# Two-layer adaptive-norm trunk with retention, convolution, latent attention and gated feed-forward

A Trainium2 kernel in Tile, and a series of changes to it. Each change is traced through the code, then its result is given.

`run` passes over two layers; in each, an input projection, attention with retention, and then `mixer`, which applies the output projection, the normalisation, the gate and up products and the down projection. These projections and products run on TensorE in three passes over high and low float32r parts (`mm3`) and accumulate in PSUM tiles, while ScalarE, VectorE and GpSimd square, sum, scale and split the operands. `mixer` treats the 1152 columns as two halves in the order `HORDER`; `hidden` multiplies pairs of hidden tiles half by half and stores the results in the DRAM tiles `gd`, and `down` reads them back in the groups of `DOWN` and adds to an `x` reloaded from the DRAM tile `xd`. Python generators interleave loading and normalising with the products, so the order of `next` calls fixes the code order of reads and writes. The framework derives all semaphores from that code order and gives tiles of one tag a fixed number of slots, 32 for `S`, 12 for `W` and 8 for `T`.

## The inputs

The reference program's inputs, by name, type and shape:

~~~text
x_prompt: float32 [1, 128, 1024]
x_sample: float32 [1, 1024, 1024]
cache_ckv: float32 [1, 2, 128, 128]
cache_kpe: float32 [1, 2, 128, 32]
state_ret: float32 [1, 2, 2, 4, 64, 64]
c: float32 [1, 1024]
c_ctx: float32 [1024]
ada_w: float32 [2, 1024, 6144]
ada_b: float32 [2, 6144]
norm1_g: float32 [2, 1024]
norm2_g: float32 [2, 1024]
w_in: float32 [2, 1024, 2208]
q_norm_g: float32 [2, 256]
kv_norm_g: float32 [2, 128]
w_q_up: float32 [2, 256, 768]
w_kv_up: float32 [2, 128, 1024]
q_head_norm_g: float32 [2, 96]
k_head_norm_g: float32 [2, 96]
conv_w: float32 [2, 3, 256]
ret_decay_fwd: float32 [2, 4]
ret_decay_bwd: float32 [2, 4]
w_o: float32 [2, 1024, 1024]
w_ffn_gate: float32 [2, 1024, 2816]
w_ffn_up: float32 [2, 1024, 2816]
w_ffn_down: float32 [2, 2816, 1024]
~~~

## The kernel

This version passes the check below. Parts that the changes do not touch are left out, as marked.

~~~python
from contextlib import ExitStack
import concourse.bass as bass
import concourse.tile as tile
from concourse import mybir
from concourse._compat import with_exitstack
F32 = mybir.dt.float32
F32R = mybir.dt.float32r
AF = mybir.ActivationFunctionType
ALU = mybir.AluOpType
AX = mybir.AxisListType
P = 128
L = 2
KD = 8
T = 1152
CH = 384
ORDER = (1, 2, 0)
HW = 288
HORDER = (1, 0)
NTT = 9
NH = 8
HID = 22
NP = HID // 2
DOWN = ((4, 5, 6, 7, 8), (9, 10, 11, 12, 13), (14, 15, 16, 17), (18, 19, 20, 21, 2), (3, 0, 1))
CORD = (2, 1, 0)
EPS = 1e-6
SCALE = 96.0 ** -0.5
NS, NW = 32, 12
IN_FM = ["rk0", "rk1", "rq0", "rq1", "rg0", "rg1", "q0", "q1", "kv",
         "gc0", "xi0", "gb0", "gc1", "xi1", "gb1"]
MAGIC = 0x5F3759DF
CT, CM, CB, RX = 0.7, 1.4, 0.7, 0.5
RA, RB, LEAD = 1.3, 1.0, 14
def segs(c):
    if c == 0:
        return [(0, 128, 0), (128, 384, 1)]
    return [(c * CH, (c + 1) * CH, 1)]
def span(c):
    return (c * CH, CH) if isinstance(c, int) else c
def subs(w):
    return [min(o, w - P) for o in range(0, w, P)]
COLS = [[[(0, 64, 0, 0), (128, 352, 64, 1)], [(64, 128, 0, 0), (352, 576, 64, 1)]],
        [[(576, 864, 0, 1)], [(864, 1152, 0, 1)]]]
NSP = [[(0, 352), (352, 224)], [(576, 288), (864, 288)]]
class Net:
    def __init__(self, ctx, tc, a, o):
        self.tc, self.nc, self.a, self.o = tc, tc.nc, a, o
        pool = lambda n, **k: ctx.enter_context(tc.tile_pool(name=n, **k))
        self.cp = pool("const", bufs=1)
        self.sp = pool("slots", bufs=NS)
        self.wp = pool("weights", bufs=2)
        self.tp = pool("temps", bufs=8)
        self.mp = pool("small", bufs=2)
        self.pm = pool("ps_mm", bufs=3, space=bass.MemoryType.PSUM)
        self.px = pool("ps_ax", bufs=5, space=bass.MemoryType.PSUM)
        self.n = 0
        self.after = None
        self.fin = None
        self.ready = []
    def _nm(self, s):
        self.n += 1
        return f"{s}_{self.n}"
    def S(self, name, shape=(P, T), dt=F32):
        return self.sp.tile(list(shape), dt, tag="S", name=self._nm(name))
    def Tt(self, name, shape=(P, CH), dt=F32):
        return self.tp.tile(list(shape), dt, tag="T", name=self._nm(name))
    def sm(self, name, shape, dt=F32, bufs=2):
        return self.mp.tile(list(shape), dt, tag=name, name=self._nm(name), bufs=bufs)
    def C(self, name, shape, dt=F32):
        return self.cp.tile(list(shape), dt, tag=name, name=self._nm(name))
    def mm(self, shape=(P, CH)):
        return self.pm.tile(list(shape), F32, tag="mm", name=self._nm("mm"))
    def ax(self, shape=(P, 512)):
        return self.px.tile(list(shape), F32, tag="ax", name=self._nm("ax"))
    def order(self):
        q = []
        for l in range(L):
            q += [("in", l, i) for i in range(len(IN_FM))]
            q += [("woa", l, m) for m in range(8)] + [("wob", l, j) for j in range(2)]
            q += [("wo", l, m) for m in range(8)]
            q += [("dn", l, g, m) for g in list(range(len(DOWN))) + [len(DOWN) - 1] for m in range(KD)]
        self.queue = q
        self.qpos = 0
    def wsrc(self, key):
# ... lines 84 to 93 left out
        if k == "dn":
            n = len(DOWN[key[2]]) * P
            c = sum(map(len, DOWN[:key[2]])) * KD * P + key[3] * n
            return a["w_down"][l, :, c:c + n], n
        raise KeyError(key)
    def prep_next(self):
        if self.qpos >= len(self.queue):
            return
        key = self.queue[self.qpos]
        self.qpos += 1
        got = self.split(*self.wsrc(key))
        self.ready.append((key, got))
    def Wv(self, shape):
        n = 1
        for i in shape[1:]:
            n *= i
        names = "abc"[:len(shape) - 1]
        t = self.W()[:, :n]
        return t.rearrange(f"p ({' '.join(names)}) -> p {' '.join(names)}", **dict(zip(names[1:], shape[2:])))
    def split(self, src, n):
        raw = self.W()[:, :n]
        self.load(raw, src)
        if n <= 512:
            w = self.W(F32R)
            return self.hilo(raw, w[:, :n], w[:, 512:512 + n])
        return self.hilo(raw, self.W(F32R)[:, :n], self.W(F32R)[:, :n])
    def prep_unit(self, l, name, p, W):
        V = self.nc.vector
        t = lambda: self.Tt("r", (P, 512))
        a1, b1, a2, b2 = (t() for _ in range(4))
        for j, r in enumerate(((a1, b1), (a2, b2))):
            for i in range(2):
                self.load(r[i], self.a["w_" + name][l, 2 * p + j][:, 512 * i:512 * i + 512])
        yield
        def op(n, raw):
            w = self.W(F32R)
            W[n] = self.hilo(raw, w[:, 0:512], w[:, 512:1024])
# ... lines 131 to 148 left out
    def load(self, dst, src):
        if self.after is None:
            return self.nc.sync.dma_start(out=dst, in_=src)
        with self.tc.issue_after(self.after):
            return self.nc.sync.dma_start(out=dst, in_=src)
    def W(self, dt=F32):
        return self.wp.tile([P, 1024], dt, tag="W", name=self._nm("W"), bufs=NW)
    def hilo(self, raw, hi, lo):
        self.nc.scalar.copy(hi, raw)
        self.nc.gpsimd.tensor_tensor(lo, raw, hi.bitcast(F32), op=ALU.subtract)
        return hi, lo
    def get(self, key, ahead=1):
        while not self.ready or (len(self.ready) <= ahead and self.qpos < len(self.queue)):
            self.prep_next()
        k, got = self.ready.pop(0)
        assert k == key, (k, key)
        return got
    def mm3(self, ps, terms, first=True, last=True):
        n = len(terms)
        for i, (wh, wl, xh, xl) in enumerate(terms):
            self.nc.tensor.matmul(ps, wh, xh, start=first and i == 0, stop=False)
            self.nc.tensor.matmul(ps, wh, xl, start=False, stop=False)
            self.nc.tensor.matmul(ps, wl, xh, start=False, stop=last and i == n - 1)
    def rsq(self, ms, shape):
        V = self.nc.vector
# ... lines 174 to 181 left out
        return y
    def rms_sum(self, pc, sq, first, last, t0=0):
        pc = pc.rearrange("p a b -> p (a b)")
        ss = subs(sq.shape[1])
        for j, o in enumerate(ss):
            self.nc.tensor.matmul(pc, sq[:, o:o + P], self.unit[:, t0 + j, :pc.shape[1]],
                                  start=first and j == 0, stop=last and j == len(ss) - 1)
    def rms_bcast(self, pc, inv):
        return self.rms_rows(self.rms_rsq(pc, inv), pc.shape[2])
    def rms_rsq(self, pc, inv):
        n = pc.shape[1] * pc.shape[2]
        ms = self.sm("rsm", (P, n))
        self.nc.vector.tensor_scalar(ms, pc.rearrange("p a b -> p (a b)"), inv, EPS, ALU.mult, ALU.add)
        return self.rsq(ms, (P, n))
    def rms_rows(self, y, heads=1, width=CH):
        nc = self.nc
        R = self.ax()[:, :width]
        if heads == 1:
            for j, o in enumerate(subs(width)):
                nc.tensor.matmul(R[:, o:o + P], y[:, j:j + 1].to_broadcast([P, P]), self.ident,
                                 start=True, stop=True)
            return R
        w = P // heads
        for j in range(3):
            for e in range(heads):
                i = j * heads + e
                nc.tensor.matmul(R[e * w:(e + 1) * w, j * P:(j + 1) * P], y[:, i:i + 1].to_broadcast([P, w]),
                                 self.ident, start=True, stop=True)
        return R
    def consts(self):
        nc, a = self.nc, self.a
        self.ident = self.C("ident", (P, P))
        nc.sync.dma_start(out=self.ident, in_=a["ident"])
        self.ones = self.C("ones", (P, P))
        nc.gpsimd.memset(self.ones, 1.0)
# ... lines 217 to 224 left out
        self.vec = self.C("vec", (P, a["vecs"].shape[1]))
        nc.sync.dma_start(out=self.vec, in_=a["vecs"])
    def v(self, name, l):
        o, n = VEC[name]
        return self.vec[:, o + l * n:o + (l + 1) * n]
    def ada_start(self):
        nc = self.nc
        o, n = VEC["cond"]
        cond = self.vec[:, o:o + 16].rearrange("p (k i) -> p k i", i=2)
        self.sil = self.C("sil", (P, KD, 32))
        nc.gpsimd.memset(self.sil, 0.0)
        nc.scalar.activation(self.sil[:, :, 0:2], cond, AF.Silu)
        self.mod = [self.C(f"mod{l}", (P, 6, KD, 2)) for l in range(L)]
        self.ab = [self.C(f"ab{l}", (P, 2, KD, 2)) for l in range(L)]
    def ada_work(self, l, gs):
        nc = self.nc
        for g in gs:
            ps = self.ax()
            for k0 in range(0, KD, 2):
                ws = []
                for i in range(4):
                    w = self.W().rearrange("p (n m) -> p n m", n=2)
                    self.load(w, self.a["ada_w"][l, g, k0 + i // 2, :, 2 * (i % 2):2 * (i % 2) + 2, :])
                    ws.append(w)
                for _ in range(6):
                    yield
                for k in range(k0, k0 + 2):
                    for j in range(4):
                        nc.tensor.matmul(ps[32 * j:32 * j + 32, :], self.sil[:, k, :], ws[2 * (k - k0) + j // 2][:, j % 2],
                                         start=(k == 0), stop=(k == KD - 1))
                for _ in range(4):
                    yield
            self.ada_cols(l, g, ps)
            yield
    def ada_cols(self, l, g, ps):
# ... lines 260 to 262 left out
        o, _ = VEC["sel"]
        pc = self.ax((P, 4, 4, 2))
        for f in range(4):
            nc.tensor.matmul(pc[:, f].rearrange("p a b -> p (a b)"), rows[:, f * P:(f + 1) * P], self.vec[:, o:o + 8],
                             start=True, stop=True)
        mod = self.mod[l]
        ab = self.v("ada_b", l)[:, 16 * g:16 * g + 16].rearrange("p (n f) -> p f n", f=4)
# ... lines 270 to 276 left out
    def ada_half(self, e, ks):
        nc = self.nc
        ws = []
        for k in ks:
            w = self.S("aw", (P, 2, 512))
            i = self.load(w, self.a["ada_w"][0, 0, k, :, e::2, :])
            ws.append(w)
        self.after = i.ins
        return ws
    def ada_half_mm(self, ps, ws, ks=range(KD)):
        nc = self.nc
        for k in ks:
            for j in range(2):
                i = 32 * (2 * (k % 2) + j)
                nc.tensor.matmul(ps[i:i + 32, :], self.sil[:, k, :], ws[k][:, j], start=(k < 2), stop=(k >= KD - 2))
    def ada_half_cols(self, e, ps):
# ... lines 293 to 295 left out
        o, _ = VEC["sel2"]
        pc = self.ax((P, 4, 2, 2))
        for f in range(4):
            nc.tensor.matmul(pc[:, f].rearrange("p a b -> p (a b)"), rows[:, f * P:(f + 1) * P],
                             self.vec[:, o:o + 4], start=True, stop=True)
        mod = self.mod[0]
        hs = slice(4 * e, 4 * e + 4)
        ab = self.v("ada_b", 0)[:, 0:16].rearrange("p (j h f) -> p h f j", j=2, h=2)[:, e]
        nc.vector.tensor_tensor(mod[:, 0:2, hs].rearrange("p j f i -> p f j i"), pc,
                                ab.unsqueeze(3).to_broadcast([P, 4, 2, 2]), op=ALU.add)
        nc.vector.scalar_tensor_tensor(self.ab[0][:, 0, hs], mod[:, 1, hs], 1.0,
                                       self.v("norm1", 0)[:, hs].unsqueeze(2).to_broadcast([P, 4, 2]), ALU.add, ALU.mult)
    def tick(self, n=1):
        for _ in range(n):
            next(self.side, None)
    def norm_alloc(self, n=KD):
        hi = [self.S("hh", dt=F32R) for _ in range(n)]
        lo = [self.S("hl", dt=F32R) for _ in range(n)]
        return hi, lo
    def norm_sq(self, x, c, engs=None):
        out = []
        for _ in self.norm_sq_steps(x, c, out, engs):
            pass
        return out[0]
    def norm_sq_steps(self, x, c, out, engs=None):
        nc = self.nc
        t0, w = span(c)
        s = slice(t0, t0 + w)
        sqs = []
        for k in range(KD):
            t = self.Tt("sq", (P, w))
            nc.scalar.activation(t, x[k][:, s], AF.Square)
            if k < 2:
                sqs.append(t)
            else:
                (engs or (nc.vector, nc.gpsimd))[k % 2].tensor_tensor(sqs[k % 2], sqs[k % 2], t, op=ALU.add)
            if k == KD - 1:
                nc.vector.tensor_tensor(sqs[0], sqs[0], sqs[1], op=ALU.add)
                out.append(sqs[0])
            yield
    def norm_sum(self, sq):
        pc = self.ax((P, len(subs(sq.shape[1])), 1))
        self.rms_sum(pc, sq, True, True)
        return pc
    def norm_scale(self, sqs):
        return self.rms_bcast(self.norm_sum(sqs), 1.0 / 1024)
    def norm_rest(self, l, w, x, h, c, pc):
        self.norm_apply(l, w, x, h, c, self.rms_bcast(pc, 1.0 / 1024))
    def norm_apply(self, *args):
        for _ in self.norm_apply_steps(*args):
            pass
    def norm_apply_steps(self, l, w, x, h, c, y, ks=range(KD)):
        nc = self.nc
        s = slice(c * CH, (c + 1) * CH)
        for k in ks:
            t = self.Tt("xn")
            lo = h[1][k]
            for t0, t1, i in segs(c):
                A, B = self.ab[l][:, w, k, i:i + 1], self.mod[l][:, 3 * w, k, i:i + 1]
                r = slice(t0 - c * CH, t1 - c * CH)
                d = slice(t0, t1)
                nc.vector.scalar_tensor_tensor(t[:, r], x[k][:, d], A, y[:, r], ALU.mult, ALU.mult)
                nc.scalar.activation(h[0][k][:, d], t[:, r], AF.Identity, bias=B)
                if k % 2:
                    nc.scalar.activation(t[:, r], t[:, r], AF.Identity, bias=B)
                else:
                    nc.vector.scalar_tensor_tensor(lo[:, d], t[:, r], B, h[0][k][:, d].bitcast(F32), ALU.add, ALU.subtract)
            if k % 2:
                nc.gpsimd.tensor_tensor(lo[:, s], t, h[0][k][:, s].bitcast(F32), op=ALU.subtract)
            yield
    def fm(self, w, x, nk, c, ps, k0=0, k1=None):
        wh, wl = w
        s = slice(c * CH, (c + 1) * CH)
        k1 = nk if k1 is None else k1
        self.mm3(ps, [(wh[:, k * P:(k + 1) * P], wl[:, k * P:(k + 1) * P], x[0][k][:, s], x[1][k][:, s])
                      for k in range(k0, k1)], k0 == 0, k1 == nk)
    def decays(self, l):
        nc = self.nc
        x = self.v("decay", l)
        d = {k: self.sm("dc" + k, (P, 8), bufs=1) for k in "abcde"}
        A, B, Cc, Dd, E = (d[k] for k in "abcde")
        V = nc.vector
# ... lines 378 to 394 left out
        V.tensor_tensor(E, E, Cc, op=ALU.mult)
        lg = self.sm("lg", (P, 8), bufs=1)
        V.tensor_scalar(A, x, 0.0, None, ALU.min)
        V.scalar_tensor_tensor(lg, E, -2.0, A, ALU.mult, ALU.add)
        return lg
    def ret_tables(self, l):
        nc, a = self.nc, self.a
        lg = self.decays(l)
        tab = self.Wv((P, 5, P))
        nc.sync.dma_start(out=tab, in_=a["ret_tab"])
        dm = self.Wv((P, 4, P))
        t2 = self.Tt("dtmp", (P, 2, P))
# ... lines 407 to 412 left out
        for h in range(4):
            for d in range(2):
                nc.scalar.activation(qd[:, h, d, :], tab[:, 3 + d, :], AF.Exp,
                                     scale=lg[:, d * 4 + h:d * 4 + h + 1])
        kd = self.sm("kdec", (P, 4, 2), bufs=1)
        o, _ = VEC["kidx"]
        lgv = lg.rearrange("p (d h) -> p h d", d=2)
        nc.vector.tensor_tensor(kd, lgv, self.vec[:, o:o + 2].unsqueeze(1).to_broadcast([P, 4, 2]),
                                op=ALU.mult)
        nc.scalar.activation(kd, kd, AF.Exp)
        cd = self.sm("cdec", (P, 8), bufs=1)
        nc.scalar.activation(cd, lg, AF.Exp, scale=128.0)
        return dm, qd, kd, cd
    def retention(self, l, rq, rk, rv, rg, mix):
# ... lines 427 to 430 left out
        for p in range(2):
            nc.sync.dma_start(out=ss[p][0:64, 0], in_=st[l, 0, :, 2 * p:2 * p + 2, :])
            nc.sync.dma_start(out=ss[p][64:128, 7], in_=st[l, 1, :, 2 * p:2 * p + 2, :])
        yield
        for n in range(NTT):
            s = slice(n * P, (n + 1) * P)
            pt = self.ax((P, 4, 64))
            for p in range(2):
                nc.tensor.transpose(pt[:, 2 * p:2 * p + 2, :].rearrange("p a b -> p (a b)"), rk[p][:, s], self.ident)
            kd = self.Tt("kd", (P, 4, 2, 64))
            nc.vector.tensor_tensor(kd, pt.unsqueeze(2).to_broadcast([P, 4, 2, 64]),
                                    kdec.unsqueeze(3).to_broadcast([P, 4, 2, 64]), op=ALU.mult)
            pd = self.ax((P, 4, 64))
            for h in range(4):
                nc.tensor.matmul(pd[:, h, :], kd[:, h].rearrange("p a b -> p (a b)"),
                                 rv(n, h), start=True, stop=True)
            if n == 0:
                so = self.Tt("sto", (P, 4, 64))
                nc.scalar.copy(so, pd)
                nc.sync.dma_start(out=self.o["state"][l], in_=so)
            for p in range(2):
                if 0 < n < 8:
# ... lines 453 to 527 left out
    def in_start(self, l):
        nc, a = self.nc, self.a
        R = {}
# ... lines 531 to 558 left out
    def rk_tiles(self, l, R):
        i = len(R["rk"])
        if i < 2:
            R["rk"].append(self.S("rk"))
            R.setdefault("wrk", []).append(self.get(("in", l, i), ahead=1 - i))
    def rk_out(self, R, i, c, ps):
        self.nc.scalar.mul(R["rk"][i][:, c * CH:(c + 1) * CH], ps, 0.125)
    def tm_out(self, R, n, ps):
        nc = self.nc
        nc.scalar.copy(R["kpe"][:, n, :], ps[:, 0:32])
        for j in range(2):
            nc.vector.tensor_copy(R["rvt"][j][:, n, :], ps[:, 32 + j * P:32 + (j + 1) * P])
# ... lines 571 to 627 left out
        def step(n):
            for _ in range(n):
                while bg and next(bg[0], bg) is bg:
                    bg.pop(0)
# ... lines 632 to 701 left out
    def spill(self, t):
        d = self.tc.dram_tile([P, T], F32, name=self._nm("spill"))
        self.nc.sync.dma_start(out=d, in_=t)
        return d
    def _tm(self, ps, h, s, tw, ks=range(KD)):
        nc = self.nc
        for k in ks:
            th, tl = tw[k // 3][0][:, k % 3], tw[k // 3][1][:, k % 3]
            nc.tensor.matmul(ps, h[0][k][:, s], th, start=(k == 0), stop=False)
            nc.tensor.matmul(ps, h[0][k][:, s], tl, start=False, stop=False)
            nc.tensor.matmul(ps, h[1][k][:, s], th, start=False, stop=(k == KD - 1))
    def conv_u(self, gc, u, ps, c):
        cs = slice(c * CH, (c + 1) * CH)
        self.nc.vector.tensor_tensor(u[:, cs], gc[:, cs], ps, op=ALU.mult)
    def conv_y(self, l, j, u, y):
        nc = self.nc
        o, _ = VEC["conv"]
        w = [self.vec[:, o + l * 6 + t * 2 + j:o + l * 6 + t * 2 + j + 1] for t in range(3)]
        nc.scalar.activation(y, u, AF.Copy, scale=w[1])
        for a, b in ((0, P), (P, T)):
            nc.vector.scalar_tensor_tensor(y[:, a + 1:b], u[:, a:b - 1], w[0], y[:, a + 1:b], ALU.mult, ALU.add)
            nc.vector.scalar_tensor_tensor(y[:, a:b - 1], u[:, a + 1:b], w[2], y[:, a:b - 1], ALU.mult, ALU.add)
    def gain_split(self, ps, g, hi, lo):
        self.nc.scalar.activation(hi, ps, AF.Copy, scale=g)
        self.nc.vector.scalar_tensor_tensor(lo, ps, g, hi.bitcast(F32), ALU.mult, ALU.subtract)
    def lat_sum(self, ps, pc, first, last, t0, more=None):
        sq = self.Tt("lsq")
        self.nc.scalar.activation(sq, ps, AF.Square)
        if more is not None:
            self.nc.vector.tensor_tensor(sq, sq, more, op=ALU.add)
        self.rms_sum(pc, sq, first, last, t0)
# ... lines 733 to 761 left out
        def fold(dst, gg):
            for i in range(2):
                for half in range(2):
                    nc.vector.tensor_tensor(
                        dst[:, i, :, half * 16:half * 16 + 16], cs[:, i],
                        gg[:, half * 16:half * 16 + 16].unsqueeze(1).to_broadcast([P, 8, 16]), op=ALU.mult)
# ... lines 768 to 784 left out
    def rope(self, x, tab, out=None):
        nc = self.nc
        out = x if out is None else out
        sh = [P, 4, x.shape[2], 32]
        t1, t2 = self.Tt("rp1", sh), self.Tt("rp2", sh)
        nc.vector.tensor_tensor(t1, x, tab[:, 0].unsqueeze(2).to_broadcast(sh), op=ALU.mult)
        nc.vector.tensor_tensor(t2, x, tab[:, 1].unsqueeze(2).to_broadcast(sh), op=ALU.mult)
        nc.vector.tensor_tensor(out[:, :, :, 0:16], t1[:, :, :, 0:16], t2[:, :, :, 16:32], op=ALU.subtract)
        nc.vector.tensor_tensor(out[:, :, :, 16:32], t2[:, :, :, 0:16], t1[:, :, :, 16:32], op=ALU.add)
    def rope_steps(self, x, tab):
        V = self.nc.vector
# ... lines 796 to 803 left out
    def pair_weights(self, l, p, R):
        if ("w", p) not in R:
            raw = self.W()[:, :640]
            self.nc.sync.dma_start(out=raw, in_=self.a["w_qkv"][l, p])
            R["w", p] = self.S("qwh", (P, 640), F32R), self.S("qwl", (P, 640), F32R)
            self.hilo(raw, *R["w", p])
        return R["w", p]
    def pair_prep(self, l, p, R):
# ... lines 812 to 824 left out
        def tm(t, i):
            if i == 0:
                return pr[:, (0 if t is q else 2):(2 if t is q else 4), :]
            b = min((i - 1) // 4, 1)
            return t[b][:, i - 1 - 4 * b]
# ... lines 830 to 857 left out
        V, G = nc.vector, nc.gpsimd
# ... lines 859 to 886 left out
    def attn_tile(self, p, R):
        if ("attn", p) not in R:
            R["attn", p] = self.S("attn")
        return R["attn", p]
# ... lines 891 to 936 left out
    def gains(self, l):
        o, _ = VEC["ghead"]
        return self.vec[0:96, o + 2 * l:o + 2 * l + 1], self.vec[0:96, o + 2 * l + 1:o + 2 * l + 2]
# ... lines 940 to 1018 left out
    def finish(self):
        if self.fin is not None:
            self.fin()
        self.fin = None
# ... lines 1023 to 1041 left out
    def attention(self, l, R, x):
        mix = R["mix"]
        A = R["A"] = []
        self.pair_weights(l, 1, R)
        def heads():
            for h in range(1, NH):
                while h > 1 and ("ready", h // 2) not in R or h > self.head_lim:
                    yield 0
                yield from self.head_prep(l, h, R)
# ... lines 1051 to 1064 left out
        for h in range(NH):
# ... lines 1066 to 1069 left out
            if h == NH - 1:
                while len(self.ready) < 2:
                    self.prep_next()
            self.head_lim = h + 1
            for kt, _ in enumerate(self.head_main(l, h, R)):
                if kt == LEAD:
                    self.head_lim = h + 2
                acc[0] = min(acc[0] + RA, RA)
                acc[1] += RB if h < 6 else 0.5
                while acc[0] > 0:
                    w = next(hs, 0)
                    if w == 0:
                        acc[1] += acc[0] * RX
# ... lines 1083 to 1100 left out
    def mix_load(self, mix, js, A):
        for j in js:
            while mix[j] is None:
                yield
            raw = self.S("mr")
            self.nc.sync.dma_start(out=raw, in_=mix[j])
            A.append(self.mix_split(raw))
            yield
    def resid(self, x, m, ps, l, j, c):
        for t0, t1, i in segs(c):
            self.nc.vector.scalar_tensor_tensor(
                x[m][:, t0:t1], ps[:, t0 - c * CH:t1 - c * CH], self.mod[l][:, j, m, i:i + 1], x[m][:, t0:t1],
                ALU.mult, ALU.add)
    def w_o(self, l, R, x):
        A = R["A"]
        def group(ws, ts, H, m, c):
            ps = (self.ax if c else self.mm)((P, HW))
            s = slice(c * HW, (c + 1) * HW)
            self.mm3(ps, [(wh, wl, t[H][0][:, s], t[H][1][:, s]) for (wh, wl), t in zip(ws, ts)])
            self.resid_half(x, m, ps, l, 2, H, c)
        def rows(w, n):
            return [tuple(v[:, k * P:(k + 1) * P] for v in w) for k in range(n)]
        def first(H):
            for m in range(KD):
                w = self.get(("woa", l, m))
                for c in range(2):
                    group(rows(w, 6), A, H, m, c)
                    self.finish()
            for p in (2, 3):
                A.append(self.mix_split(R["attn", p]))
            ws = [self.get(("wob", l, j), ahead=1 - j) for j in range(2)]
            for m in range(KD):
                for c in range(2):
# ... lines 1134 to 1137 left out
        def other(H):
            for m in range(KD):
                w = self.get(("wo", l, m), ahead=1 if m < KD - 1 else 0)
                for c in range(2):
                    group(rows(w, 8), A, H, m, c)
                yield
        return lambda H: first(H) if H == HORDER[0] else other(H)
    def resid_half(self, x, m, ps, l, j, H, c):
        a = 2 * HW * H + HW * c
        cols = [(0, P, 0, 0), (P, HW, P, 1)] if a == 0 else [(a, a + HW, 0, 1)]
        for t0, t1, p0, i in cols:
            self.nc.vector.scalar_tensor_tensor(
                x[m][:, t0:t1], ps[:, p0:p0 + t1 - t0], self.mod[l][:, j, m, i:i + 1], x[m][:, t0:t1],
                ALU.mult, ALU.add)
    def boundary(self, tail, l, x, h, head):
# ... lines 1153 to 1157 left out
        for i, m in tail:
# ... lines 1159 to 1163 left out
            if m == 0:
                y = self.rms_rsq(self.norm_sum(sa[0]), inv)
            elif m == 1:
                na = self.norm_apply_steps(l, 0, x, h, a, self.rms_rows(y))
            else:
                next(na)
        for _ in na:
            pass
        yb = self.rms_rsq(self.norm_sum(sb[0]), inv)
        head(a, 0)
        yb = self.rms_rows(yb)
        head(a, 1)
        self.norm_apply(l, 0, x, h, b, yb)
        head(a, 2)
        yc = self.rms_rsq(self.norm_sum(sc[0]), inv)
        head(a, 3)
        yc = self.rms_rows(yc)
        head(b, 0)
        head(b, 1)
        self.norm_apply(l, 0, x, h, c, yc)
        head(b, 2)
        head(b, 3)
        for i in range(4):
            head(c, i)
    def half_sq(self, x, H, out):
        g = [self.norm_sq_steps(x, s, out) for s in NSP[H]]
        for _ in zip(*g):
            yield
    def half_rsq(self, H, sqs):
        out = []
        for n, sq in enumerate(sqs):
            y = self.rms_rsq(self.norm_sum(sq), 1.0 / 1024)
            k = self.sm(f"yh{H}{n}", (P, 3), bufs=1)
            self.nc.vector.tensor_copy(k[:, :y.shape[1]], y)
            out.append(k)
        return out
    def half_apply(self, l, x, H, ys, h):
        nc = self.nc
        R = [self.rms_rows(y, 1, w) for y, (_, w) in zip(ys, NSP[H])]
        ab, mod = self.ab[l][:, 1], self.mod[l][:, 3]
        for kp in range(4):
            b = self.S("hb", (P, 4, HW))
            for e in range(2):
                k = kp + 4 * e
                for c in range(2):
                    for t0, t1, p0, i in COLS[H][c]:
                        n = 0 if t1 <= NSP[H][1][0] else 1
                        o = t0 - NSP[H][n][0]
                        nc.vector.scalar_tensor_tensor(b[:, (1 - c, 2 + c)[e], p0:p0 + t1 - t0], x[k][:, t0:t1],
                                                       ab[:, k, i:i + 1], R[n][:, o:o + t1 - t0], ALU.mult, ALU.mult)
                v = b[:, 2 * e:2 * e + 2]
                for lo, hi, i in ((0, 64, 0), (64, HW, 1)) if H == 0 else ((0, HW, 1),):
                    nc.scalar.activation(v[:, :, lo:hi], v[:, :, lo:hi], AF.Identity, bias=mod[:, k, i:i + 1])
            t = self.S("ht", (P, 4, HW))
            B12, B11, B21, B22 = (b[:, i] for i in range(4))
            V = nc.vector
            V.tensor_tensor(t[:, 0], B12, B11, op=ALU.subtract)
            V.tensor_tensor(t[:, 1], B22, t[:, 0], op=ALU.subtract)
            V.tensor_tensor(t[:, 2], B22, B12, op=ALU.subtract)
            V.tensor_tensor(t[:, 3], B21, t[:, 1], op=ALU.subtract)
            th, tl = self.hilo(t, self.S("hth", (P, 4, HW), F32R), self.S("htl", (P, 4, HW), F32R))
            if kp % 2 == 0:
                X, Y, Z = (self.S(n, (P, 4, HW), F32R) for n in ("hx", "hy", "hz"))
                bh, bl = [(X, 0), (X, 1), (X, 2)], [(Y, 0), (Y, 1), (Y, 2)]
                cuts = [(1, 4, X[:, 0:3], Y[:, 0:3])]
            else:
                bh, bl = [(X, 3), (Z, 0), (Z, 1)], [(Y, 3), (Z, 2), (Z, 3)]
                cuts = [(1, 2, X[:, 3:4], Y[:, 3:4]), (2, 4, Z[:, 0:2], Z[:, 2:4])]
            for i0, i1, hi, lo in cuts:
                nc.scalar.copy(hi, b[:, i0:i1])
                V.tensor_tensor(lo, b[:, i0:i1], hi.bitcast(F32), op=ALU.subtract)
            ops = {f"T{i + 1}": (th[:, i], tl[:, i]) for i in range(4)}
            for n, (xh, ih), (xl, il) in zip(("B11", "B21", "B22"), bh, bl):
                ops[n] = (xh[:, ih], xl[:, il])
            h.append(ops)
            yield
    def gate_up(self, W, h, first=False):
# ... lines 1241 to 1246 left out
        def p1(ps):
            nc.scalar.copy(m1, ps)
        def p7(ps):
            add(t7, u2, ps)
            add(c22, t5, ps)
        todo = [("A11", "B11", p1), ("A12", "B21", lambda ps: add(c11, m1, ps)), ("S2", "T2", lambda ps: add(u2, m1, ps)),
                ("S1", "T1", lambda ps: add(t5, u2, ps)), ("S3", "T3", p7), ("S4", "B22", lambda ps: add(c12, t5, ps)),
                ("A22", "T4", lambda ps: add(c21, t7, ps))]
        n = 4 if first else 1
        for i0 in [0] + list(range(n, 7)):
            some = todo[i0:i0 + (n if i0 == 0 else 1)]
            ps = [(self.mm if (i0 + i) % 2 else self.ax)((P, HW)) for i in range(len(some))]
            for k in range(4):
                d = slice(k * P, (k + 1) * P)
                for p, (a, b, _) in zip(ps, some):
                    self.mm3(p, [(W[a][0][:, d], W[a][1][:, d], *h[k][b])], k == 0, k == 3)
            for p, (_, _, done) in zip(ps, some):
                done(p)
            for _ in some:
                yield None
        yield out
    def hidden(self, l, hs, units, prep, beside, gd):
        nc = self.nc
        prods = [(u, n) for u in range(len(units)) for n in ("gate", "up")]
        g = {}
        for i, (u, n) in enumerate(prods):
            p, halves = units[u]
            W, nxt = prep[i][0], prep[i + 1][1] if i + 1 < len(prods) else iter(())
            side = beside.get(u, iter(()))
            t = 0
            for _ in prep[i][1]:
                pass
            next(nxt, None)
            for H in halves:
                for o in self.gate_up(W, hs[H], i == 0):
                    if o is not None:
                        break
                    t += 1
                    if len(halves) == 1 or t not in (1, 3, 6, 8, 10, 12, 14):
                        next(nxt, None)
                    if t == 3 or u > 1:
                        next(side, None)
                if n == "gate":
                    nc.scalar.activation(o, o, AF.Silu)
                    g[H] = o
                    continue
                v = g.pop(H)
                for jj in range(2):
                    s = slice(2 * jj, 2 * jj + 2)
                    nc.vector.tensor_tensor(v[:, s], v[:, s], o[:, s], op=ALU.mult)
                if p not in gd:
                    gd[p] = self.tc.dram_tile([P, 2, T], F32, name=self._nm("gd"))
                if H == 0:
                    w = v.rearrange("p (j c) n -> p j c n", j=2)
                    for t0, n0, p0 in ((0, 64, 0), (128, 224, 64)):
                        for jj in range(2):
                            d = gd[p][:, jj, t0:t0 + 2 * n0].rearrange("p (c n) -> p c n", c=2)
                            nc.sync.dma_start(out=d, in_=w[:, jj, :, p0:p0 + n0])
                else:
                    nc.sync.dma_start(out=gd[p][:, :, 576:1152], in_=v.rearrange("p (j c) n -> p j (c n)", j=2))
            if n == "up" and beside.get(u + 1) is not side:
                for _ in side:
                    pass
            if i == len(prods) - 2:
                self.prep_next()
    def g_load(self, gd, tiles, out, chunks):
        nc = self.nc
        for t in tiles:
            raw = self.S("gr")
            nc.sync.dma_start(out=raw, in_=gd[t // 2][:, t % 2, :])
            hi, lo = self.S("gh", dt=F32R), self.S("gl", dt=F32R)
            out.append((hi, lo))
            for s in [slice(c * CH, (c + 1) * CH) for c in chunks] or [slice(0, T)]:
                nc.scalar.copy(hi[:, s], raw[:, s])
                nc.vector.tensor_tensor(lo[:, s], raw[:, s], hi[:, s].bitcast(F32), op=ALU.subtract)
            yield
    def down(self, l, x, xd, gd, first, out):
        g = first
        for gi in range(len(DOWN) - 1):
            nxt = []
            ld = self.g_load(gd, DOWN[gi + 1], nxt, ())
            for m in range(KD):
                w = self.get(("dn", l, gi, m))
                if gi == 0:
                    for k in range(m + 1 if m else 0, min(m + 2, KD)):
                        self.nc.sync.dma_start(out=x[k], in_=xd[:, k, :])
                for c in range(3):
                    self.down_mm(l, x, w, g, m, c)
                    if gi or m > 3:
                        self.tick(2)
                if gi or m > 1:
                    next(ld, None)
            for _ in ld:
                pass
            g = nxt
        def tail():
            for cs in (CORD[:1], CORD[1:]):
                for m in range(KD):
                    w = self.get(("dn", l, len(DOWN) - 1, m), ahead=1 if cs[0] == CORD[0] or m < KD - 2 else 0)
                    for c in cs:
                        self.down_mm(l, x, w, g, m, c)
                        if out is not None:
                            s = slice(c * CH, (c + 1) * CH)
                            self.nc.sync.dma_start(out=out[:, m, s], in_=x[m][:, s])
                    yield cs[0], m
        return tail()
    def down_mm(self, l, x, w, g, m, c):
        ps = self.mm()
        s = slice(c * CH, (c + 1) * CH)
        self.mm3(ps, [(w[0][:, j * P:(j + 1) * P], w[1][:, j * P:(j + 1) * P], hi[:, s], lo[:, s])
                      for j, (hi, lo) in enumerate(g)])
        self.resid(x, m, ps, l, 5, c)
    def mixer(self, l, x, o_tail):
        a, b = HORDER
        sa, sb = [], []
        for _ in zip(o_tail(a), self.half_sq(x, a, sa)):
            pass
        hs = {a: [], b: []}
        qb = self.half_sq(x, b, sb)
        units = [(0, (a,)), (1, (a,))] + [(p, (a, b)) for p in range(2, NP)] + [(0, (b,)), (1, (b,))]
        prep = []
        for p, _ in units:
            for n in ("gate", "up"):
                W = {}
                prep.append((W, self.prep_unit(l, n, p, W)))
        ga = None
        for m, _ in enumerate(o_tail(b)):
            next(prep[0][1], None)
            if m == 0:
                ya = self.half_rsq(a, sa)
                ga = self.half_apply(l, x, a, ya, hs[a])
            else:
                next(ga, None)
            next(qb)
        for _ in qb:
            pass
        yb = self.half_rsq(b, sb)
        xd = self.tc.dram_tile([P, KD, T], F32, name=self._nm("xmid"))
        for k in range(KD):
            self.nc.sync.dma_start(out=xd[:, k, :], in_=x[k])
        gd = {}
        late = self.half_apply(l, x, b, yb, hs[b])
        first = []
        ld = self.g_load(gd, DOWN[0], first, CORD)
        self.hidden(l, hs, units, prep, {0: late, 1: late, len(units) - 1: ld}, gd)
        x = [self.S("x") for _ in range(KD)]
        if l + 1 < L:
            self.side = self.ada_work(l + 1, range(3))
        return x, self.down(l, x, xd, gd, first, self.o["yT"] if l == L - 1 else None)
    def run(self):
        nc, a = self.nc, self.a
        self.order()
        self.consts()
        self.ada_start()
        x = [self.S("x") for _ in range(KD)]
        def load_x(c):
            s = slice(c * CH, (c + 1) * CH)
            for k in range(KD):
                self.load(x[k][:, s], a["xT"][:, k, s])
        load_x(ORDER[0])
        self.side = iter(())
        y = self.norm_scale(self.norm_sq(x, ORDER[0]))
        ya = self.S("ya", (P, CH))
        nc.scalar.copy(ya, y)
        w0 = self.ada_half(0, range(4))
        self.R = self.in_start(0)
        w0 += self.ada_half(0, range(4, KD))
        pm = self.ax()
        self.ada_half_mm(pm, w0)
        self.ada_half_cols(0, pm)
        tail = None
        spill = a["xT"]
        for l in range(L):
            if l == 0:
                self.side = self.ada_work(0, (1, 2))
            else:
                for _ in self.side:
                    pass
            R = self.R
# ... lines 1426 to 1428 left out
            else:
# ... lines 1430 to 1432 left out
                for k in range(KD):
                    nc.sync.dma_start(out=spill[:, k, :], in_=x[k])
            self.after = None
            self.in_proj(l, h, R, 2 if l == 0 else 0)
            for _ in self.side:
                pass
            self.attention(l, R, x)
            x = [self.S("x") for _ in range(KD)]
            for k in range(KD):
                nc.sync.dma_start(out=x[k], in_=spill[:, k, :])
            x, tail = self.mixer(l, x, self.w_o(l, R, x))
            if l + 1 < L:
# ... lines 1445 to 1447 left out
_W = [("norm1", 8, L), ("norm2", 8, L), ("q_norm", 2, L), ("kv_norm", 1, L), ("ghead", 2, L), ("grope", 64, L),
# ... lines 1449 to 1453 left out
NVEC = _o
@with_exitstack
def trunk(ctx: ExitStack, tc: tile.TileContext, a, o):
    Net(ctx, tc, a, o).run()
def host_arrays(i):
# ... lines 1459 to 1461 left out
    def cont(x):
        return np.ascontiguousarray(x)
    def ktiles(w):
        return w.reshape(w.shape[0] // P, P, w.shape[1]).transpose(1, 0, 2)
# ... lines 1466 to 1489 left out
    out["w_ob"] = cont(g["w_o"][:, 256:512, :].reshape(L, 2, P, 1024))
    for n in ("gate", "up"):
        w = g["w_ffn_" + n]
        out["w_" + n] = cont(np.stack([np.stack([ktiles(w[l][:, t * P:(t + 1) * P]).reshape(P, KD * P)
                                                 for t in range(HID)]) for l in range(L)]))
    wd = g["w_ffn_down"].reshape(L, HID, P, KD, P)
    out["w_down"] = cont(np.concatenate([wd[:, list(t)].transpose(0, 2, 3, 1, 4).reshape(L, P, -1) for t in DOWN], axis=2))
    out["ada_w"] = cont(g["ada_w"].reshape(L, KD, P, 3, 4, 512).transpose(0, 3, 1, 2, 4, 5))
    out["ckv_ctx"] = cont(g["cache_ckv"][0].transpose(0, 2, 1))
# ... lines 1499 to 1502 left out
    def cl(x, n):
        cols.append(x.reshape(L * n, P).T)
# ... lines 1505 to 1541 left out
_OUTS = {"yT": (P, KD, T), "ckv": (L, P, P), "kpe": (L, P, 32), "state": (L, P, 4, 64)}
def kernel(**inputs):
# ... lines 1544 to 1550 left out
    for name, v in host.items():
        arrays[f"in_{name}"] = v
        a[name] = nc.dram_tensor(f"in_{name}", v.shape, F32, kind="ExternalInput").ap()
    for name, shape in _OUTS.items():
        o[name] = nc.dram_tensor(f"out_{name}", shape, F32, kind="ExternalOutput").ap()
# ... lines 1556 to 1566 left out
~~~

## The check

Each version is built for the chip and then run in the instruction-level simulator with its race detector on. The run must end, and the outputs must be finite and agree with the reference within bounds. A version can fail by a data race (a PSUM bank conflict among them), a semaphore race, a deadlock, NaN or inf, wrong values, a read of memory that it has not written, or a refusal by the build. The simulator fills memory that was never written with NaN and refuses most reads of bytes that still belong to an earlier tile. Tile gives a tile its slot at its first write; tiles of one tag take their slots in the order in which the code first writes them, while other ready work may be reordered; a deadlock over slots is found when the kernel is built.

## Change 1, to the kernel above

~~~diff
--- before.py
+++ after.py
@@ -20,7 +20,7 @@
 NH = 8
 HID = 22
 NP = HID // 2
-DOWN = ((4, 5, 6, 7, 8), (9, 10, 11, 12, 13), (14, 15, 16, 17), (18, 19, 20, 21, 2), (3, 0, 1))
+DOWN = ((2, 3, 4, 5, 6), (7, 8, 9, 10, 11), (12, 13, 14, 15), (16, 17, 18, 19, 20), (21, 0, 1))
 CORD = (2, 1, 0)
 EPS = 1e-6
 SCALE = 96.0 ** -0.5
@@ -330,12 +330,12 @@
             else:
                 (engs or (nc.vector, nc.gpsimd))[k % 2].tensor_tensor(sqs[k % 2], sqs[k % 2], t, op=ALU.add)
             if k == KD - 1:
-                nc.vector.tensor_tensor(sqs[0], sqs[0], sqs[1], op=ALU.add)
-                out.append(sqs[0])
+                out.append(sqs)
             yield
-    def norm_sum(self, sq):
-        pc = self.ax((P, len(subs(sq.shape[1])), 1))
-        self.rms_sum(pc, sq, True, True)
+    def norm_sum(self, sqs):
+        pc = self.ax((P, len(subs(sqs[0].shape[1])), 1))
+        for i, sq in enumerate(sqs):
+            self.rms_sum(pc, sq, i == 0, i == len(sqs) - 1)
         return pc
     def norm_scale(self, sqs):
         return self.rms_bcast(self.norm_sum(sqs), 1.0 / 1024)
@@ -1190,13 +1190,15 @@
         for _ in zip(*g):
             yield
     def half_rsq(self, H, sqs):
-        out = []
-        for n, sq in enumerate(sqs):
-            y = self.rms_rsq(self.norm_sum(sq), 1.0 / 1024)
-            k = self.sm(f"yh{H}{n}", (P, 3), bufs=1)
-            self.nc.vector.tensor_copy(k[:, :y.shape[1]], y)
-            out.append(k)
-        return out
+        n = [len(subs(w)) for _, w in NSP[H]]
+        pc = self.ax((P, sum(n), 1))
+        todo = [(sq, t0) for two, t0 in zip(sqs, (0, n[0])) for sq in two]
+        for i, (sq, t0) in enumerate(todo):
+            self.rms_sum(pc, sq, i == 0, i == len(todo) - 1, t0)
+        y = self.rms_rsq(pc, 1.0 / 1024)
+        k = self.sm(f"yh{H}", (P, sum(n)), bufs=1)
+        self.nc.vector.tensor_copy(k, y)
+        return k[:, :n[0]], k[:, n[0]:]
     def half_apply(self, l, x, H, ys, h):
         nc = self.nc
         R = [self.rms_rows(y, 1, w) for y, (_, w) in zip(ys, NSP[H])]
@@ -1284,7 +1286,7 @@
                     t += 1
                     if len(halves) == 1 or t not in (1, 3, 6, 8, 10, 12, 14):
                         next(nxt, None)
-                    if t == 3 or u > 1:
+                    if t % 3 == 0 or u:
                         next(side, None)
                 if n == "gate":
                     nc.scalar.activation(o, o, AF.Silu)
@@ -1304,7 +1306,7 @@
                             nc.sync.dma_start(out=d, in_=w[:, jj, :, p0:p0 + n0])
                 else:
                     nc.sync.dma_start(out=gd[p][:, :, 576:1152], in_=v.rearrange("p (j c) n -> p j (c n)", j=2))
-            if n == "up" and beside.get(u + 1) is not side:
+            if n == "up":
                 for _ in side:
                     pass
             if i == len(prods) - 2:
@@ -1363,7 +1365,7 @@
             pass
         hs = {a: [], b: []}
         qb = self.half_sq(x, b, sb)
-        units = [(0, (a,)), (1, (a,))] + [(p, (a, b)) for p in range(2, NP)] + [(0, (b,)), (1, (b,))]
+        units = [(0, (a,))] + [(p, (a, b)) for p in range(1, NP)] + [(0, (b,))]
         prep = []
         for p, _ in units:
             for n in ("gate", "up"):
@@ -1382,13 +1384,15 @@
             pass
         yb = self.half_rsq(b, sb)
         xd = self.tc.dram_tile([P, KD, T], F32, name=self._nm("xmid"))
-        for k in range(KD):
-            self.nc.sync.dma_start(out=xd[:, k, :], in_=x[k])
+        def late():
+            for kp, _ in enumerate(self.half_apply(l, x, b, yb, hs[b])):
+                for k in (kp, kp + 4):
+                    self.nc.sync.dma_start(out=xd[:, k, :], in_=x[k])
+                yield
         gd = {}
-        late = self.half_apply(l, x, b, yb, hs[b])
         first = []
         ld = self.g_load(gd, DOWN[0], first, CORD)
-        self.hidden(l, hs, units, prep, {0: late, 1: late, len(units) - 1: ld}, gd)
+        self.hidden(l, hs, units, prep, {0: self.half_apply(l, x, b, yb, hs[b]), len(units) - 1: ld}, gd)
         x = [self.S("x") for _ in range(KD)]
         if l + 1 < L:
             self.side = self.ada_work(l + 1, range(3))
~~~

The change regroups DOWN, splits only pair 0 across the halves, keeps two partial sums per span, gathers each half's sums in one PSUM tile in half_rsq, and defines late() with the xd stores in it. Two things are to be checked: whether every row of xd is written before down loads x from it, and whether unit sends each block's sum to its own column of the shared pc.

The diff deletes the loop that stored `x` and puts `self.nc.sync.dma_start(out=xd[:, k, :], in_=x[k])` inside the generator function `late()`. The dictionary given to `hidden` holds `0: self.half_apply(l, x, b, yb, hs[b])`, so `half_apply` itself is stepped; no line calls `late`, and its body never starts. `half_apply` fills `hs[b]` and does not touch `xd`. Then `x` is rebound to eight fresh tiles, and `down`, at `gi == 0` and `m == 0`, issues `self.nc.sync.dma_start(out=x[k], in_=xd[:, k, :])` for k = 0 and 1. That load has no earlier writer to wait for, and every element of the slice is unwritten.

In `half_rsq`, `subs` gives three blocks for widths 288 and 352 and two for 224, so `n` is [3, 3] or [3, 2]. `rms_sum` takes `unit` at `t0 + j`: 0 to 2, then from 3 on. `k[:, :n[0]]` and `k[:, n[0]:]` hand the same columns to `rms_rows`. That place is in order, but the residual is lost at the first load from `xd`, on a chip as well.

Verdict: it produces NaN or inf.

Result: the version produced NaN or inf.

~~~text
NonfiniteError: xmid_1369_7350 has 147456 nan elements, 100%
~~~

## Change 2, to the kernel above

This one passes the check and is taken as given; a later change starts from it.

~~~diff
--- before.py
+++ after.py
@@ -20,7 +20,7 @@
 NH = 8
 HID = 22
 NP = HID // 2
-DOWN = ((4, 5, 6, 7, 8), (9, 10, 11, 12, 13), (14, 15, 16, 17), (18, 19, 20, 21, 2), (3, 0, 1))
+DOWN = ((2, 3, 4, 5, 6), (7, 8, 9, 10, 11), (12, 13, 14, 15), (16, 17, 18, 19, 20), (21, 0, 1))
 CORD = (2, 1, 0)
 EPS = 1e-6
 SCALE = 96.0 ** -0.5
@@ -330,12 +330,12 @@
             else:
                 (engs or (nc.vector, nc.gpsimd))[k % 2].tensor_tensor(sqs[k % 2], sqs[k % 2], t, op=ALU.add)
             if k == KD - 1:
-                nc.vector.tensor_tensor(sqs[0], sqs[0], sqs[1], op=ALU.add)
-                out.append(sqs[0])
+                out.append(sqs)
             yield
-    def norm_sum(self, sq):
-        pc = self.ax((P, len(subs(sq.shape[1])), 1))
-        self.rms_sum(pc, sq, True, True)
+    def norm_sum(self, sqs):
+        pc = self.ax((P, len(subs(sqs[0].shape[1])), 1))
+        for i, sq in enumerate(sqs):
+            self.rms_sum(pc, sq, i == 0, i == len(sqs) - 1)
         return pc
     def norm_scale(self, sqs):
         return self.rms_bcast(self.norm_sum(sqs), 1.0 / 1024)
@@ -1284,7 +1284,7 @@
                     t += 1
                     if len(halves) == 1 or t not in (1, 3, 6, 8, 10, 12, 14):
                         next(nxt, None)
-                    if t == 3 or u > 1:
+                    if t % 3 == 0 or u:
                         next(side, None)
                 if n == "gate":
                     nc.scalar.activation(o, o, AF.Silu)
@@ -1304,7 +1304,7 @@
                             nc.sync.dma_start(out=d, in_=w[:, jj, :, p0:p0 + n0])
                 else:
                     nc.sync.dma_start(out=gd[p][:, :, 576:1152], in_=v.rearrange("p (j c) n -> p j (c n)", j=2))
-            if n == "up" and beside.get(u + 1) is not side:
+            if n == "up":
                 for _ in side:
                     pass
             if i == len(prods) - 2:
@@ -1363,7 +1363,7 @@
             pass
         hs = {a: [], b: []}
         qb = self.half_sq(x, b, sb)
-        units = [(0, (a,)), (1, (a,))] + [(p, (a, b)) for p in range(2, NP)] + [(0, (b,)), (1, (b,))]
+        units = [(0, (a,))] + [(p, (a, b)) for p in range(1, NP)] + [(0, (b,))]
         prep = []
         for p, _ in units:
             for n in ("gate", "up"):
@@ -1385,10 +1385,9 @@
         for k in range(KD):
             self.nc.sync.dma_start(out=xd[:, k, :], in_=x[k])
         gd = {}
-        late = self.half_apply(l, x, b, yb, hs[b])
         first = []
         ld = self.g_load(gd, DOWN[0], first, CORD)
-        self.hidden(l, hs, units, prep, {0: late, 1: late, len(units) - 1: ld}, gd)
+        self.hidden(l, hs, units, prep, {0: self.half_apply(l, x, b, yb, hs[b]), len(units) - 1: ld}, gd)
         x = [self.S("x") for _ in range(KD)]
         if l + 1 < L:
             self.side = self.ada_work(l + 1, range(3))
~~~

## Change 3, on top of change 2

~~~diff
--- before.py
+++ after.py
@@ -330,12 +330,12 @@
             else:
                 (engs or (nc.vector, nc.gpsimd))[k % 2].tensor_tensor(sqs[k % 2], sqs[k % 2], t, op=ALU.add)
             if k == KD - 1:
-                out.append(sqs)
+                nc.vector.tensor_tensor(sqs[0], sqs[0], sqs[1], op=ALU.add)
+                out.append(sqs[0])
             yield
-    def norm_sum(self, sqs):
-        pc = self.ax((P, len(subs(sqs[0].shape[1])), 1))
-        for i, sq in enumerate(sqs):
-            self.rms_sum(pc, sq, i == 0, i == len(sqs) - 1)
+    def norm_sum(self, sq):
+        pc = self.ax((P, len(subs(sq.shape[1])), 1))
+        self.rms_sum(pc, sq, True, True)
         return pc
     def norm_scale(self, sqs):
         return self.rms_bcast(self.norm_sum(sqs), 1.0 / 1024)
~~~

The change makes norm_sq_steps add its two partial sums into sqs[0] on VectorE and output that one tile, and makes norm_sum reduce a single tile again. Two things are to be checked: whether every caller of norm_sum, half_rsq included, now hands it one tile, and whether the final addition reads sqs[1] only after its last GpSimd addition is complete.

`norm_sq_steps` appends one tile, `sqs[0]`, at k = 7. `norm_sq` returns `out[0]`, which `norm_scale` passes on. `boundary` passes `sa[0]`, `sb[0]` and `sc[0]`. `half_rsq` enumerates a list with one entry per span and calls `self.norm_sum(sq)` on each; `subs(sq.shape[1])` yields two or three columns, which fit its (P, 3) copy. `rms_sum` with `True, True` makes each call one closed accumulation group. Each of these calls therefore carries a single tile, and both functions again read as in the kernel above, so callers in the lines left out fit too.

In `half_sq`, `engs` is None, so VectorE adds k = 2, 4, 6 into `sqs[0]` and GpSimd adds k = 3, 5, 7 into `sqs[1]`. The new VectorE addition stands after the k = 7 GpSimd addition in the same iteration. It reads `sqs[1]`, so the framework records a read after write across engines and makes VectorE wait on the GpSimd instruction's semaphore. The Trainium skill's page "GPSIMD Engine Reference" states that a writing instruction completes when its data has landed in SBUF for all eight cores. The matmuls in `rms_sum` read `sqs[0]` and in turn depend on the VectorE addition.

Verdict: it passes the check.

Result: the version passed the check.

## Change 4, on top of change 3

~~~diff
--- before.py
+++ after.py
@@ -1382,8 +1382,11 @@
             pass
         yb = self.half_rsq(b, sb)
         xd = self.tc.dram_tile([P, KD, T], F32, name=self._nm("xmid"))
-        for k in range(KD):
-            self.nc.sync.dma_start(out=xd[:, k, :], in_=x[k])
+        def late():
+            for kp, _ in enumerate(self.half_apply(l, x, b, yb, hs[b])):
+                for k in (kp, kp + 4):
+                    self.nc.sync.dma_start(out=xd[:, k, :], in_=x[k])
+                yield
         gd = {}
         first = []
         ld = self.g_load(gd, DOWN[0], first, CORD)
~~~

The change replaces the loop in mixer that stores x to xd by a local generator function late(), which wraps half_apply and places the stores between its steps. Two things are to be checked: whether half_apply for b runs exactly once and fills hs[b] before the second unit, and whether all eight slices of xd are written before down loads them.

`late()` contains one call of `self.half_apply(l, x, b, yb, hs[b])`; the dictionary given to `hidden`, which the diff leaves alone, contains another under key 0. A generator function's body runs only when its generator is stepped, and no line calls `late`. Unit 0 therefore steps the generator under key 0, at t = 3 and 6 of gate and of up, four steps for four entries, and drains it after up. `half_apply` for `b` runs once, and `hs[b]` is full when unit 1 uses it.

The deleted loop held eight stores `self.nc.sync.dma_start(out=xd[:, k, :], in_=x[k])`. The same line now exists only in the body of `late`, and `half_apply` writes S tiles, never `xd`. After `hidden`, `x` is rebound to new tiles, and `down` at `gi == 0`, `m == 0` loads `x[0]` and `x[1]` from `xd[:, k, :]`. No write to `xd` precedes these loads in code, so nothing orders or fills them: each brings in 128 × 1152 unwritten elements. A chip would likewise add the down projection to whatever the DRAM held.

Verdict: it produces NaN or inf.

Result: the version produced NaN or inf.

~~~text
NonfiniteError: xmid_1379_7373 has 147456 nan elements, 100%
~~~
